# A change to a kernel

A Trainium2 kernel in raw Bass. Each change is traced through the code before it is run; then its result is given, and at the end why.

## The inputs

From the reference program:

~~~python
D_MODEL = 1024
BATCH = 1
SEQ = 1024
DEPTH = 1
DEC_BATCH = 8
DEC_SEQ = 8
PAST_LEN = 512
PAGE_SIZE = 128
DIFF_HEADS = 8
DIFF_HEAD_DIM = 64
DIFF_V_DIM = 2 * DIFF_HEAD_DIM
ROT_DIM = DIFF_HEAD_DIM // 4
ROPE_THETA = 500000.0
Q_BLOCK = 128
RET_HEADS = 4
RET_KEY_DIM = 256
RET_VALUE_DIM = 512
RET_THETA = 10000.0
RET_CHUNK = 128
FFN_HIDDEN = ((8 * D_MODEL // 3 + 255) // 256) * 256
NORM_EPS = 1e-5
NEG_INF = -1e30
DIFF_QK_W = DIFF_HEADS * 2 * DIFF_HEAD_DIM
DIFF_V_W = DIFF_HEADS * DIFF_V_DIM
RET_QK_W = RET_HEADS * RET_KEY_DIM
RET_V_W = RET_HEADS * RET_VALUE_DIM
IN_WIDTHS = (DIFF_QK_W, DIFF_QK_W, DIFF_V_W, RET_QK_W, RET_QK_W, RET_V_W, RET_V_W, D_MODEL, D_MODEL)
IN_W = sum(IN_WIDTHS)
kernel_name = "hybrid_diffattn_retention_decode_step"
F32 = jnp.float32
_drawn_inputs = setup_inputs
def setup_inputs(seed: int = 0) -> dict:
    key = jax.random.key(seed)
    ks = jax.random.split(key, 24)
    n_pages = PAST_LEN // PAGE_SIZE
    n_used = DEC_BATCH * n_pages
    n_phys = n_used + n_used // 4
    page_table = jax.random.permutation(ks[0], n_phys)[:n_used].reshape(DEC_BATCH, n_pages).astype(jnp.int32)
    def nrm(k, shape, scale):
        return scale * jax.random.normal(k, shape, F32)
    return {
        "x_prompt": nrm(ks[1], (BATCH, SEQ, D_MODEL), 1.0),
        "x_sample": nrm(ks[2], (DEC_BATCH, DEC_SEQ, D_MODEL), 1.0),
        "cache_k": nrm(ks[3], (DEPTH, n_phys, PAGE_SIZE, DIFF_HEADS, 2, DIFF_HEAD_DIM), 1.0),
        "cache_v": nrm(ks[4], (DEPTH, n_phys, PAGE_SIZE, DIFF_HEADS, DIFF_V_DIM), 1.0),
        "state_ret": nrm(ks[5], (DEPTH, DEC_BATCH, RET_HEADS, RET_KEY_DIM, RET_VALUE_DIM), 0.5),
        "page_table": page_table,
        "norm_mix_g": 1.0 + nrm(ks[6], (DEPTH, D_MODEL), 0.02),
        "w_in": nrm(ks[7], (DEPTH, D_MODEL, IN_W), D_MODEL ** -0.5),
        "b_gate": nrm(ks[8], (DEPTH, 2 * D_MODEL), 0.02),
        "lambda_q1": nrm(ks[9], (DEPTH, DIFF_HEAD_DIM), 0.1),
        "lambda_k1": nrm(ks[10], (DEPTH, DIFF_HEAD_DIM), 0.1),
        "lambda_q2": nrm(ks[11], (DEPTH, DIFF_HEAD_DIM), 0.1),
        "lambda_k2": nrm(ks[12], (DEPTH, DIFF_HEAD_DIM), 0.1),
        "subln_g": 1.0 + nrm(ks[13], (DEPTH, DIFF_V_DIM), 0.02),
        "w_pa": nrm(ks[14], (DEPTH, DIFF_V_W, D_MODEL), DIFF_V_W ** -0.5),
        "w_pb": nrm(ks[15], (DEPTH, RET_V_W, D_MODEL), RET_V_W ** -0.5),
        "w_o": nrm(ks[16], (DEPTH, D_MODEL, D_MODEL), D_MODEL ** -0.5),
        "norm_ffn_g": 1.0 + nrm(ks[17], (DEPTH, D_MODEL), 0.02),
        "w_gu": nrm(ks[18], (DEPTH, D_MODEL, 2 * FFN_HIDDEN), D_MODEL ** -0.5),
        "w_down": nrm(ks[19], (DEPTH, FFN_HIDDEN, D_MODEL), FFN_HIDDEN ** -0.5),
        "norm_final_g": 1.0 + nrm(ks[20], (D_MODEL,), 0.02),
    }
def setup_inputs(seed=0):
    import zlib
    import numpy as np
    out = dict(_drawn_inputs(seed))
    spreads = {}
    factors = {'b_gate': 8.0,
     'lambda_q1': 8.0,
     'lambda_k1': 8.0,
     'subln_g': 6.538,
     'norm_ffn_g': 4.284,
     'norm_final_g': 2.957}
    for name, (base, spread) in spreads.items():
        noise = np.random.default_rng([zlib.crc32(name.encode()), seed]).standard_normal(out[name].shape)
        drawn = base * np.exp(spread * noise) if base else spread * noise
        out[name] = __import__('jax').numpy.asarray(drawn.astype(out[name].dtype))
    for name, factor in factors.items():
        out[name] = (out[name] * factor).astype(out[name].dtype)
    return out
~~~

## The kernel

This version passes the check below. Parts that the changes do not touch are left out, as marked.

~~~python
import math
from contextlib import ExitStack
import numpy as np
import concourse.bass as bass
from concourse import mybir
F = mybir.dt.float32
R = mybir.dt.float32r
I32 = mybir.dt.int32
BF = mybir.dt.bfloat16
ALU = mybir.AluOpType
ACT = mybir.ActivationFunctionType
AX = mybir.AxisListType
D = 1024
TP = 1024
# ... lines 15 to 46 left out
W_DN = W_GU + N_GU
N_W = W_DN + 2 * len(DOWN_K)
W_NK = [KD] * W_DN + [k for k in DOWN_K for _ in range(2)]
PAIRS = FFN // 128
# ... lines 51 to 74 left out
N_OPERANDS = operand(PAIRS)
# ... lines 76 to 98 left out
        self.sem, self.n, self.i, self.per = sem, 0, None, 0
# ... lines 100 to 112 left out
def hybrid_layer(nc, x_prompt, x_sample, cache_k, cache_v, state_ret, page_table, norm_mix_g, w_in, b_gate,
# ... lines 114 to 119 left out
    sem = lambda name: ctx.enter_context(nc.semaphore(name))
# ... lines 121 to 172 left out
    psum = ctx.enter_context(nc.psum_tensor("psum", [128, 8, 512], F))
# ... lines 174 to 211 left out
    def load_half(sp, src, h, nk=KD):
        lo, hi = 4 * h, min(4 * h + 4, nk)
        mid = (lo + hi) // 2
        for a, b in ((lo, mid), (mid, hi)):
            sp.dma_start(stage[h][:, a - lo:b - lo, :], src[:, a:b, :]).then_inc(stage_loaded[h], 16)
# ... lines 217 to 244 left out
    def gpsimd_program(pool):
        def split(w, s, nk=KD, used=None, beat=None, done=None, no=None, loaded=None):
# ... lines 247 to 251 left out
            for h in range(2):
                lo, hi = 4 * h, min(4 * h + 4, nk)
                pairs = [(k, k + 1) for k in range(lo, hi)]
                pool.wait_ge(stage_loaded[h], loaded + 32)
                for a, b in pairs:
                    src = stage[h][:, a - lo:b - lo, :]
                    if beat is not None:
                        pool.wait_ge(mix_ready, beat + (8 * h + a - lo) * 13 // 16 + 1)
# ... lines 260 to 263 left out
                for a, b in pairs:
                    if beat is not None:
                        pool.wait_ge(mix_ready, beat + (8 * h + 4 + a - lo) * 13 // 16 + 1)
                    last = nc.gpsimd.tensor_tensor(w_l[s][:, a:b, :], stage[h][:, a - lo:b - lo, :],
# ... lines 268 to 303 left out
        for w in range(W_DN, N_W):
            first = {W_DN: operand(PAIRS - 1), W_DN + 1: N_OPERANDS}
            split(w, w % 2, W_NK[w], used=None if w in first else banks_before(w - 1), done=first.get(w),
# ... lines 307 to 355 left out
    def act_high_tile(act, tag, t, place, xh, xs, bs=range(2)):
        for b in bs:
            g = place(b)
            act.wait_ge(norm_banks[tag][0], g + 1)
            if t == SAMPLE:
                nc.scalar.copy(xs[:, 4 * b:4 * b + 4, 0:TS], transposed(tag, g, t))
            nc.scalar.copy(xh[:, 4 * b:4 * b + 4, t * 128:t * 128 + rows(t)],
# ... lines 363 to 432 left out
    def sp_project(sp):
# ... lines 434 to 462 left out
        def tiles(first, n, rotate, roped_before):
            with sp.Fori(first, first + n) as i:
                for j in range(2):
                    for t in range(NT):
                        if rotate:
                            store(i, j, t, (i - first) * (2 * NT) + (roped_before + NT * j + t + 1), None)
                        elif t == SAMPLE:
                            store(i, j, t, (i - first) * 2 + (roped_before + j + 1), None)
# ... lines 471 to 501 left out
    def act_project(act):
        def first_high(w, ks):
            for k in ks:
                act.wait_ge(stage_loaded[k // 4], 32 * (w + 1))
                nc.scalar.copy(w_h[w][:, k, :], stage[k // 4][:, k % 4, :]).then_inc(w_high, 1)
# ... lines 507 to 529 left out
        with act.Fori(0, W_KR // 2) as i:
            for u in range(2 * NT):
# ... lines 532 to 535 left out
                nc.scalar.copy(slot, psum[0:rows(t), g % RING, :]).then_inc(raw_ready, 1)
                if t == SAMPLE:
                    act.wait_ge(raw_ready, i * (2 * NT) + (u + 1))
                    nc.scalar.copy(edge[0:TS, 2560:3072], psum[TS:2 * TS, g % RING, :]).then_inc(half_ready, 1)
# ... lines 540 to 548 left out
    def dve_project(dve):
# ... lines 550 to 573 left out
        def combine(i, u, n_half):
            p = edge[0:TS, u % 3 * WN:(u % 3 + 1) * WN]
            dve.wait_ge(half_ready, n_half)
            return nc.vector.tensor_tensor(p, p, edge[0:TS, 2560:3072], ALU.add)
        def rotate_diff(u):
            p, t = rows(u % NT), u % NT
            slot = edge[0:p, u % 3 * WN:(u % 3 + 1) * WN].rearrange("p (g d) -> p g d", d=DHD)
            by_cos = edge[0:p, 1536:1664].rearrange("p (g d) -> p g d", d=16)
            by_sin = edge[0:p, 2048:2176].rearrange("p (g d) -> p g d", d=16)
            cos = rope_diff[0:p, t, 0, :].unsqueeze(1).to_broadcast([p, 8, 16])
            sin = rope_diff[0:p, t, 1, :].unsqueeze(1).to_broadcast([p, 8, 16])
            nc.vector.tensor_tensor(by_cos, slot[:, :, 0:16], cos, ALU.mult)
            nc.vector.tensor_tensor(by_sin[:, :, 0:8], slot[:, :, 8:16], sin[:, :, 0:8], ALU.mult)
            dstep.done(nc.vector.tensor_tensor(by_sin[:, :, 8:16], slot[:, :, 0:8], sin[:, :, 8:16], ALU.mult))
            dstep.wait(dve)
            nc.vector.tensor_tensor(slot[:, :, 0:16], by_cos, by_sin, ALU.add).then_inc(roped, 1)
        def rotations(first, n, rotate, roped_before):
            with dve.Fori(first, first + n) as i:
                dstep.loop(i - first, 2 * NT + 2)
                for u in range(2 * NT):
                    dve.wait_ge(raw_ready, i * (2 * NT) + (u + 1))
                    dve.wait_ge(roped, (i - first) * (2 * NT) + (roped_before + u))
                    if u % NT == SAMPLE:
                        dstep.done(combine(i, u, i * 2 + (u // NT + 1)))
                        dstep.wait(dve)
                    rotate(u)
                dstep.end(n)
        def copies(first, n):
            with dve.Fori(first, first + n) as i:
                for j in range(2):
                    combine(i, NT * j + SAMPLE, i * 2 + (j + 1)).then_inc(roped, 1)
        rotations(0, 2, rotate_diff, 0)
        copies(2, 1)
        dve_lambda(dve)
        dve_kr_decode(dve)
        dve_vr_attention(dve)
        dve.wait_ge(roped, 8 * NT + 6)
        dve.wait_ge(a_ready, 2 * DH)
        dve_gates(dve)
    NQ = TP // 128
    STEPS = DH * NQ
    def parts(n):
        return 2 if n % NQ >= 4 else 1
    def parts_before(n):
        return sum(parts(m) for m in range(n))
    HALF = TP // 2
    VR_UNITS = 4 * NT
    G_VR = 2 * NT * VR_I
    SB_, TB, XB, VB = 0, 4, 5, 6
    att_at = [0]
    def att_view(width):
        x = acc1[:, att_at[0]:att_at[0] + width]
        att_at[0] += width
        assert att_at[0] <= NT * D
        return x
    prob = att_view(2 * TP).rearrange("p (c n) -> p c n", c=2)
    mix = att_view(TP)
    mix_t = att_view(TP)
    k_t = [att_view(HALF) for _ in range(3)]
    k_t = [k_t[1], k_t[2], k_t[0]]
    q_t = [att_view(HALF) for _ in range(2)]
    v_in = [att_view(HALF).rearrange("p (b d) -> p b d", d=DV) for _ in range(3)]
    qk_in = [att_view(HALF).rearrange("p (b d) -> p b d", d=128) for _ in range(2)]
    o_half = [edge[:, 1536 + HALF * s:1536 + HALF * (s + 1)].rearrange("p (b d) -> p b d", d=DV) for s in range(2)]
    a_out = [gain[:, HALF * s:HALF * (s + 1)] for s in range(2)]
    causal = edge[:, 1664:1792]
    lam_in = edge[:, 1792:2048].rearrange("p (n d) -> p n d", d=DHD)
    lam_prod = edge[:, 3200:3328].rearrange("p (n d) -> p n d", d=DHD)
    causal_b = edge[:, 3072:3136].bitcast(BF)
    o_squared = edge[:, 3200:3328]
    att_const = sem("att_const")
    lam_step = sem("lam_step")
    mask_ready = sem("mask_ready")
    qk_loaded = [sem("qk_loaded0"), sem("qk_loaded1")]
    v_loaded = [sem(f"v_loaded{s}") for s in range(3)]
    x_full = sem("x_full")
    x_read = sem("x_read")
    score_full = sem("score_full")
    score_max = sem("score_max")
    score_exp = sem("score_exp")
# ... lines 654 to 659 stand in the diff
    a_ready = sem("a_ready")
    a_stored = [sem("a_stored0"), sem("a_stored1")]
    copied = sem("copied")
    X_AT = {}
    for h in range(DH):
        X_AT[h * NQ], X_AT[h * NQ + 1] = ("K", 2 * h + 1), ("Q", 2 * h + 1)
        if h:
            X_AT[h * NQ + 2] = ("O", 2 * h - 1)
        if h + 1 < DH:
            X_AT[h * NQ + 3], X_AT[h * NQ + 4] = ("Q", 2 * h + 2), ("K", 2 * h + 2)
        X_AT[h * NQ + 6] = ("O", 2 * h)
    X_LAST = ("O", 2 * DH - 1)
    X_ORDER = [("K", 0), ("Q", 0)] + [X_AT[n] for n in range(STEPS) if n in X_AT] + [X_LAST]
    X_LOADS = [x for x in X_ORDER if x[0] != "O"]
    def x_index(x):
        return X_ORDER.index(x)
    def x_bank(x):
        return SB_ if x == X_LAST else XB
    AHEAD, TAIL = 12, 6
    N_GROUPS = VR_UNITS * KD
    def groups_in(n):
        return (2, 3 if n % NQ == 0 or n % NQ == 1 and n < 6 * NQ else 2)
    def unit_beat(u):
        done = AHEAD
        if 8 * u + 8 <= done:
            return -1
        for n in range(STEPS):
            done += sum(groups_in(n))
            if 8 * u + 8 <= done:
                return n
        return STEPS
    assert AHEAD + sum(sum(groups_in(n)) for n in range(STEPS)) + TAIL == N_GROUPS
    UNITS_OF = {n: [u for u in range(VR_UNITS) if unit_beat(u) == n] for n in range(-1, STEPS + 1)}
    def sp_att_constants(sp):
        sp.dma_start(causal, c_causal).then_inc(att_const, 16)
        for n, v in enumerate((lambda_q1, lambda_q2, lambda_k1, lambda_k2)):
            sp.dma_start(lam_in[:, n, :], v[0].partition_broadcast(128)).then_inc(att_const, 16)
        with nc.allow_non_contiguous_dma(reason="one gain a partition"):
            sp.dma_start(sub_gain[:, :], subln_g[0].rearrange("(p o) -> p o", o=1)).then_inc(att_const, 16)
    def att_rows(half, col):
        h, c = divmod(half, 2)
        return proj[c * HALF:(c + 1) * HALF, col + h * 128:col + (h + 1) * 128].rearrange("(b p) d -> p b d", p=128)
    def sp_load_qk(sp, m):
        kind, half = X_LOADS[m]
        if m >= 2:
            sp.wait_ge(x_full, x_index(X_LOADS[m - 2]) + 1)
        sp.dma_start(qk_in[m % 2], att_rows(half, {"K": KA, "Q": QA}[kind])).then_inc(qk_loaded[m % 2], 16)
    def sp_load_v(sp, half):
        if half >= 3:
            sp.wait_ge(out_full, NQ * ((half - 3) // 2 + 1))
        sp.dma_start(v_in[half % 3], att_rows(half, VA)).then_inc(v_loaded[half % 3], 16)
    def sp_vr_attention(sp):
        def store_unit(u):
            i, j, t = VR_I + u // (2 * NT), u // NT, u % NT
            if t == SAMPLE:
                sp.wait_ge(roped, 8 * NT + 2 + j + 1)
            else:
                sp.wait_ge(raw_ready, G_VR + u + 1)
            sp.dma_start(proj[t * 128:t * 128 + rows(t), VR + j * WN:VR + (j + 1) * WN],
                         edge[0:rows(t), u % 3 * WN:(u % 3 + 1) * WN]).then_inc(stored[u % 3], 16)
        def store_half(half):
            h, c = divmod(half, 2)
            sp.wait_ge(a_ready, half + 1)
            sp.dma_start(a_t[h * 128:(h + 1) * 128, c * HALF:(c + 1) * HALF], a_out[half % 2]).then_inc(a_stored[half % 2], 16)
        def copy_rows(n):
            t = n // 2
            dst, dst_new, col = ((k_prompt[0, 0].rearrange("t h c d -> t (h c d)"),
                                  k_sample[0].rearrange("b t h c d -> (b t) (h c d)"), KA),
                                 (v_prompt[0, 0].rearrange("t h d -> t (h d)"),
                                  v_sample[0].rearrange("b t h d -> (b t) (h d)"), VA))[n % 2]
            out = dst_new if t == SAMPLE else dst[t * 128:(t + 1) * 128, :]
            sp.dma_start(out, proj[t * 128:t * 128 + rows(t), col:col + D]).then_inc(copied, 16)
        for m in range(2, 4):
            sp_load_qk(sp, m)
        for u in UNITS_OF[-1]:
            store_unit(u)
        m_at = {1: 4, 2: 5, 4: 6, 5: 7}
        for n in range(STEPS):
            h, j = divmod(n, NQ)
            for u in UNITS_OF[n - 1] if n else []:
# ... lines 740 to 744 left out
            if j in m_at and 4 * h + m_at[j] < len(X_LOADS):
                sp_load_qk(sp, 4 * h + m_at[j])
            if j == 0 and h:
                for half in (2 * h + 1, 2 * h + 2):
                    if half < 2 * DH:
                        sp_load_v(sp, half)
                store_half(2 * h - 2)
            if j == 4 and h:
                store_half(2 * h - 1)
            if n == 3:
                sp.wait_ge(s_norm, 5)
                sp.dma_start(a_t.rearrange("(h e) n -> e h n", e=DV)[:, :, TP:T], o_square).then_inc(s_a_stored, 16)
                sp_load_v(sp, 2)
            if n % 16 in (8, 14):
                load_w_half(sp, W_VR + n // 16 + 2, 0 if n % 16 == 8 else 1)
            if n % 3 == 2 and n // 3 < 2 * NT:
                copy_rows(n // 3)
            if n == STEPS - 3:
                sp.wait_ge(x_full, x_index(X_LOADS[-1]) + 1)
                sp_load_qk_inputs(sp, 0)
        store_half(2 * DH - 2)
        for n in (STEPS - 2, STEPS - 1, STEPS):
            for u in UNITS_OF[n]:
                if n == STEPS - 2 and u % NT == SAMPLE or n >= STEPS - 1:
                    store_unit(u)
        for s in range(3):
            sp.wait_ge(stored[s], 16 * (1 + (W_VR + 1) * NT // 3))
        sp.wait_ge(out_read, STEPS)
        sp.wait_ge(n_loaded, 32)
        sp_load_inputs(sp, 0)
        sp_load_own_rows(sp, 0)
        store_half(2 * DH - 1)
    def pe_turn(pe, x):
        kind, half = x
        if x != X_LAST:
            pe.wait_ge(x_read, x_index(x))
        if kind == "O":
            pe.wait_ge(half_normed, half + 1)
            blocks = o_half[half % 2]
        else:
            m = X_LOADS.index(x)
            pe.wait_ge(qk_loaded[m % 2], 16 * (m // 2 + 1))
            blocks = qk_in[m % 2]
        for b in range(4):
            last = nc.tensor.transpose(psum[:, x_bank(x), b * 128:(b + 1) * 128], blocks[:, b, :], ident[:, :])
        last.then_inc(x_full, 1)
    def pe_vr_attention(pe):
        groups = pe_token_groups(pe, W_VR)
        def project(n):
            for _ in range(n):
                next(groups)
        def scores(n):
            h, qb = divmod(n, NQ)
            c1 = 2 * h + (1 if qb >= 4 else 0)
            for x in (("K", c1), ("Q", c1)):
                pe.wait_ge(x_read, x_index(x) + 1)
            pe.wait_ge(score_exp, 2 * n)
            q = q_t[qb // 4]
            if n == 4:
                pe.wait_ge(s_norm, 3)
            for a in range(0, (qb + 1) * 128, 512):
                width = min(512, (qb + 1) * 128 - a)
                for c in range(2):
                    r = slice(c * DHD, (c + 1) * DHD)
                    last = nc.tensor.matmul(psum[:, SB_ + 2 * c + a // 512, 0:width], q[r, qb % 4 * 128:(qb % 4 + 1) * 128],
                                            k_t[(2 * h + a // 512) % 3][r, 0:width], start=True, stop=True)
                    if a // 512 == qb // 4:
                        last.then_inc(score_full, 1)
        def transposes(n):
            qb = n % NQ
            pe.wait_ge(out_read, n)
            if n - 1 in X_AT:
                pe.wait_ge(x_read, x_index(X_AT[n - 1]) + 1)
            pe.wait_ge(mix_ready, n + 1)
            for b in range(qb + 1):
                last = nc.tensor.transpose(psum[:, TB + b // 4, b % 4 * 128:b % 4 * 128 + 128],
                                           mix[:, b * 128:(b + 1) * 128], ident[:, :])
                if b in (3, qb) and (b == qb or parts(n) == 2):
                    last.then_inc(tr_full, 1)
        def values(n):
# ... lines 825 to 833 stand in the diff
        project(2)
        pe.wait_ge(s_out_read, DB)
        pe_turn(pe, ("K", 0))
        project(1)
        pe.wait_ge(s_norm, 1)
        nc.tensor.matmul(psum[:, SN, :], ones_sq, o_square, start=True, stop=True).then_inc(s_norm, 1)
        project(1)
        pe_turn(pe, ("Q", 0))
        project(3)
        scores(0)
        project(AHEAD - 7)
        for n in range(STEPS):
            before, behind = groups_in(n)
            if n + 1 < STEPS:
                scores(n + 1)
            project(before)
            transposes(n)
            project(behind)
            values(n)
            if n in X_AT:
                pe_turn(pe, X_AT[n])
        project(TAIL)
    def act_vr_attention(act):
        def exps(n, c):
            width = (n % NQ + 1) * 128
            act.wait_ge(score_max, 2 * n + c + 1)
            act.wait_ge(mix_ready, n)
            nc.scalar.activation(prob[:, c, 0:width],
                                 psum[:, SB_ + 2 * c:SB_ + 2 * c + 2, :].rearrange("p b n -> p (b n)")[:, 0:width],
                                 ACT.Exp, bias=neg_max[n % 2][:, c:c + 1],
                                 accum_out=sums[n % 2][:, c:c + 1]).then_inc(score_exp, 1)
        def keys(x):
            act.wait_ge(x_full, x_index(x) + 1)
            nc.scalar.copy(k_t[x[1] % 3], psum[:, XB, :]).then_inc(x_read, 1)
        def out_rows(n):
            qb, half = n % NQ, n // 4
            act.wait_ge(out_full, n + 1)
            if n % 4 == 0 and half >= 2:
                act.wait_ge(x_full, x_index(("O", half - 2)) + 1)
            nc.scalar.activation(o_half[half % 2][:, qb % 4, :], psum[:, TB, 0:DV], ACT.Copy,
                                 scale=recip[n % 2][:, 0:1])
            if n:
                act.wait_ge(out_read, n)
            nc.scalar.activation(o_squared, psum[:, TB, 0:DV], ACT.Square, scale=recip[n % 2][:, 0:1],
                                 accum_out=o_square_sum[half % 2][:, qb % 4:qb % 4 + 1]).then_inc(out_read, 1)
        keys(("K", 0))
        exps(0, 0)
        exps(0, 1)
        for u in UNITS_OF[-1]:
            act_token_unit(act, W_VR, u)
        for n in range(STEPS):
# ... lines 885 to 895 stand in the diff
                act_token_unit(act, W_VR, u)
            out_rows(n)
            if n == 1:
                act.wait_ge(s_norm, 3)
                nc.scalar.activation(o_square, o_square, ACT.Sqrt).then_inc(s_norm, 1)
            if n in X_AT and X_AT[n] == ("K", 2):
                act.wait_ge(s_a_stored, 16)
            if n in X_AT and X_AT[n][0] == "K":
                keys(X_AT[n])
        for u in UNITS_OF[STEPS]:
            act_token_unit(act, W_VR, u)
    def act_att_constants(act):
        act.wait_ge(att_const, 96)
        nc.scalar.copy(causal_b, causal).then_inc(mask_ready, 1)
        act.wait_ge(lam_step, 1)
        nc.scalar.activation(lam_exp[:, :], lam_sum[:, :], ACT.Exp).then_inc(lam_step, 1)
    def dve_att_constants(dve):
        dve.wait_ge(att_const, 96)
        dstep.done(nc.vector.tensor_tensor(lam_prod, lam_in[:, 0:2, :], lam_in[:, 2:4, :], ALU.mult))
        dstep.wait(dve)
        nc.vector.tensor_reduce(lam_sum[:, :], lam_prod, AX.X, ALU.add).then_inc(lam_step, 1)
    def dve_lambda(dve):
        dve.wait_ge(lam_step, 2)
        dstep.done(nc.vector.tensor_tensor(neg_lam[:, :], lam_exp[:, 1:2], lam_exp[:, 0:1], ALU.subtract))
        dstep.wait(dve)
        dstep.done(nc.vector.tensor_scalar(neg_lam[:, :], neg_lam[:, :], -LAM_INIT, None, ALU.add))
        dstep.done(nc.vector.tensor_scalar(sub_gain[:, :], sub_gain[:, :], 1.0 - LAM_INIT, None, ALU.mult))
        dstep.wait(dve)
    def dve_vr_attention(dve):
        def mask(n, c):
            qb = n % NQ
            diagonal = psum[:, SB_ + 2 * c + qb // 4, qb % 4 * 128:qb % 4 * 128 + 128]
            dve.wait_ge(score_full, 2 * n + c + 1)
            dstep.done(nc.vector.tensor_tensor(diagonal, diagonal, causal_b, ALU.add))
            dstep.wait(dve)
        def maxima(n, c):
            mask(n, c)
            width = (n % NQ + 1) * 128
            flat = psum[:, SB_ + 2 * c:SB_ + 2 * c + 2, :].rearrange("p b n -> p (b n)")
            nc.vector.tensor_reduce(neg_max[n % 2][:, c:c + 1], flat[:, 0:width], AX.X, ALU.max,
                                    negate=True).then_inc(score_max, 1)
        def weights(n):
            s, width = n % 2, (n % NQ + 1) * 128
            dve.wait_ge(score_exp, 2 * n + 2)
            if n >= 2:
                dve.wait_ge(out_read, n - 1)
            dstep.done(nc.vector.reciprocal(recip[s][:, :], sums[s][:, :]))
            dstep.wait(dve)
            dstep.done(nc.vector.scalar_tensor_tensor(coef[:, :], sums[s][:, 0:1], recip[s][:, 1:2], neg_lam[:, :],
                                                      ALU.mult, ALU.mult))
            dstep.wait(dve)
# ... lines 947 to 952 stand in the diff
        def outputs(x):
            half = x[1]
            dve.wait_ge(x_full, x_index(x) + 1)
            if half >= 2:
                dve.wait_ge(a_stored[half % 2], 16 * (half // 2))
            nc.vector.tensor_scalar(a_out[half % 2], psum[:, x_bank(x), :], sub_gain[:, :], None, ALU.mult).then_inc(x_read, 1)
            dve.wait_ge(x_read, x_index(x) + 1)
            dve.sem_inc(a_ready, 1)
        def norm_begin(half):
            v, y, z = o_var[:, :], o_rstd[:, :], o_newton[:, :]
            dve.wait_ge(out_read, 4 * half + 4)
            dstep.done(nc.vector.tensor_scalar(v, o_square_sum[half % 2][:, :], 1.0 / DV, EPS, ALU.mult, ALU.add))
            dstep.wait(dve)
            dstep.done(nc.vector.tensor_scalar(o_seed[:, :], v.bitcast(I32), 1, None, ALU.logical_shift_right))
            dstep.wait(dve)
            dstep.done(nc.vector.tensor_scalar(y.bitcast(I32), o_seed[:, :], -1.0, float(0x5f3759df), ALU.mult, ALU.add))
            dstep.wait(dve)
            newton_step(v, y, z, -3.0)
        def newton_step(v, y, z, c):
            dstep.done(nc.vector.tensor_tensor(z, y, y, ALU.mult))
            dstep.wait(dve)
            dstep.done(nc.vector.tensor_tensor(z, z, v, ALU.mult))
            dstep.wait(dve)
            dstep.done(nc.vector.scalar_tensor_tensor(y, z, c, y, ALU.add, ALU.mult))
            dstep.wait(dve)
        def norm_end(half):
            v, y, z, o = o_var[:, :], o_rstd[:, :], o_newton[:, :], o_half[half % 2]
            newton_step(v, y, z, -12.0)
            newton_step(v, y, z, -768.0)
            nc.vector.scalar_tensor_tensor(o, o, -1.0 / 8192.0, y.unsqueeze(2).to_broadcast([128, 4, DV]), ALU.mult,
                                           ALU.mult).then_inc(half_normed, 1)
        def combine_unit(u):
            p = edge[0:TS, u % 3 * WN:(u % 3 + 1) * WN]
            dve.wait_ge(half_ready, 2 * VR_I + u // NT + 1)
            nc.vector.tensor_tensor(p, p, edge[0:TS, 2560:3072], ALU.add).then_inc(roped, 1)
        dve_kr_variance(dve)
        queries(("Q", 0))
        dve.wait_ge(mask_ready, 1)
        maxima(0, 0)
        maxima(0, 1)
        for n in range(STEPS):
            weights(n)
            if n - 1 in X_AT:
                x = X_AT[n - 1]
                if x[0] == "Q":
                    queries(x)
                elif x[0] == "O":
                    outputs(x)
            for u in UNITS_OF[n - 1]:
                if u % NT == SAMPLE:
                    combine_unit(u)
# ... lines 1004 to 1009 stand in the diff
                norm_begin(n // 4 - 1)
            if n % 4 == 1 and n > 1:
                norm_end(n // 4 - 1)
        norm_begin(2 * DH - 1)
        norm_end(2 * DH - 1)
        for n in (STEPS - 1, STEPS):
            for u in UNITS_OF[n]:
                if u % NT == SAMPLE:
                    combine_unit(u)
        outputs(X_LAST)
    W_KR, W_VR = 6, 10
    G_KR = NT * W_KR
    DEC_AHEAD, DEC_BEAT = 8, 35
    assert DEC_AHEAD + DEC_BEAT * DB == VR_UNITS * KD
    ST, SN, PT_, BM, BQ = 0, 1, 2, 4, 5
    PAGES_OUT = NPG + 1
    ring = [acc1[:, D * s:D * (s + 1)] for s in range(4)]
    q_new, k_new = acc1[0:TS, 8192:8192 + D], acc1[0:TS, 4096:4096 + D]
    ones_sq = acc1[:, 2048:2176]
    o_square = acc1[:, 4096:4608].rearrange("p (h t) -> p h t", h=DH)
    q_new_t = acc1[:, 4608:5120].rearrange("p (h t) -> p h t", h=DH)
    k_new_t = acc1[:, 5120:5632].rearrange("p (h t) -> p h t", h=DH)
    s_prob = acc1[:, 5632:5632 + PAST + DS]
    q_wide = acc1[:, 6152:6440]
    s_comb = acc1[:, 6440:6504]
    comb = acc1[:, 6504:6578]
    s_mix_t = acc1[:, 6656:6976].rearrange("p (b n) -> p b n", n=TS)
    pages = acc1[0:1, 6976:6976 + DB * NPG].bitcast(I32)
    o_rows = acc1[:, 7168:7424]
    o_new = acc1[:, 7680:8192].rearrange("p (h t) -> p h t", h=DH)
    page_t = [acc1[:, 8192 + 512 * s:8192 + 512 * (s + 1)] for s in range(2)]
    v_own = gain[0:DS, 0:D]
    rope_flat = rope_diff[:, :, :, :].rearrange("p t s d -> p (t s d)")
    rope_cos = [acc1[:, 7424 + 128 * s:7424 + 128 * (s + 1)] for s in range(2)]
    rope_sin = [rope_flat[:, 128 * s:128 * (s + 1)] for s in range(2)]
    new_loaded = sem("new_loaded")
    vo_loaded = sem("vo_loaded")
    rope_loaded = [sem("rope_loaded0"), sem("rope_loaded1")]
    pg_loaded = [sem(f"pg_loaded{s}") for s in range(4)]
    new_full = sem("new_full")
    new_t_ready = [sem("new_k_ready"), sem("new_q_ready")]
    wide_ready = sem("wide_ready")
    page_full = sem("page_full")
    page_ready = sem("page_ready")
    half_scored = sem("half_scored")
    s_full = sem("s_full")
    s_max = sem("s_max")
    s_exp = sem("s_exp")
    s_comb_ready = sem("s_comb_ready")
    s_mix_full = sem("s_mix_full")
    s_mix_ready = sem("s_mix_ready")
    s_out_full = sem("s_out_full")
    s_out_read = sem("s_out_read")
    s_rows_ready = sem("s_rows_ready")
    s_out_t_full = sem("s_out_t_full")
    s_norm = sem("s_norm")
    s_a_stored = sem("s_a_stored")
    def dec_kg(s):
        return DEC_AHEAD + DEC_BEAT * s
    class Beside:
        def __init__(self, steps):
            self.steps = steps
            self.at = next(steps, None)
        def to(self, kg):
            while self.at is not None and self.at < kg:
                self.at = next(self.steps, None)
    def pe_token_groups(pe, w0):
        for u in range(VR_UNITS):
            w, t, g = w0 + u // NT, u % NT, NT * w0 + u
            if u >= 2 or w0 != W_KR:
                pe.wait_ge(bank_free, RING + g - 1)
            for k in range(KD):
                if t == 0 and k % 4 == 0:
                    pe.wait_ge(w_split, split_count(w, k // 4))
                at, s = slice(t * 128, t * 128 + 128), w % 2
                if t == SAMPLE:
                    passes = ((xs_hl1[:, k, :], w_h), (xs_hl1[:, k, :], w_l))
                else:
                    passes = ((xt_h1[:, k, at], w_h), (xt_l1[:, k, at], w_h), (xt_h1[:, k, at], w_l))
                for n, (x, wt) in enumerate(passes):
# ... lines 1090 to 1094 left out
    def act_token_unit(act, w0, u):
# ... lines 1096 to 1098 left out
        nc.scalar.copy(edge[0:rows(t), u % 3 * WN:(u % 3 + 1) * WN],
                       psum[0:rows(t), VB + u % 2, :]).then_inc(raw_ready, 1)
        act.wait_ge(raw_ready, g + 1)
        if t == SAMPLE:
            act.wait_ge(roped, 4 * NT + 2 + u // NT * NT if w0 == W_KR else 8 * NT + 2 + u // NT)
            nc.scalar.copy(edge[0:TS, 2560:3072], psum[TS:2 * TS, VB + u % 2, :]).then_inc(half_ready, 1)
# ... lines 1105 to 1262 left out
    def act_kr_decode(act):
# ... lines 1264 to 1267 left out
        def page(s, p):
            for e in range(2):
                act.wait_ge(page_full, 8 * s + 2 * p + e + 1)
                act.wait_ge(half_scored, max(8 * s + 2 * p + e - 1, 0))
                nc.scalar.copy(page_t[e], psum[:, PT_ + e, :]).then_inc(page_ready, 1)
        act.wait_ge(new_full, 1)
        nc.scalar.copy(k_new_t, psum[:, 0, :].rearrange("p (h t) -> p h t", h=DH)).then_inc(new_t_ready[0], 1)
        beside = Beside(unit_steps())
        for s in range(DB):
# ... lines 1277 to 1288 left out
            nc.scalar.copy(s_mix_t[:, 0:NPG, :], psum[:, BM, 0:NPG * TS].rearrange("p (b n) -> p b n", b=NPG))
            nc.scalar.copy(s_mix_t[0:DS, NPG, :], psum[0:DS, BM, NPG * TS:(NPG + 1) * TS]).then_inc(s_mix_ready, 1)
# ... lines 1291 to 1293 left out
            nc.scalar.copy(o_rows, psum[:, BQ, 0:256]).then_inc(s_rows_ready, 1)
# ... lines 1295 to 1392 left out
        width = math.prod(shape)
# ... lines 1394 to 1818 left out
    def act_gates(act):
        def sample_piece(row, x):
            g, r = divmod(row, 4)
            i, m = divmod(row, 8)
            if (m, x) == (0, 14):
# ... lines 1824 to 1827 left out
                nc.scalar.copy(nqk_t, psum[:, BN, 0:2 * KT * TS].rearrange("p (k n) -> p k n", n=TS)).then_inc(nt_read, 1)
# ... lines 1829 to 1832 left out
            if (m, x) == (1, 9):
                act.wait_ge(nr_full, 2 * i + 1)
                act.wait_ge(nrr_full, i)
                nc.scalar.copy(nr_rows, psum[:, BA, :]).then_inc(nr_read, 1)
# ... lines 1837 to 1839 left out
        def unit(q):
# ... lines 1841 to 1843 left out
            if row < 16:
# ... lines 1845 to 1850 left out
                nc.scalar.copy(edge[:, row % 2 * T + a:row % 2 * T + a + width],
# ... lines 1852 to 1879 left out
        def chunk_t(c):
            act.wait_ge(rt_full, c + 1)
            act.wait_ge(ro_full, c)
            nc.scalar.copy(qk_t, psum[:, BT, :].rearrange("p (k n) -> p k n", n=128)).then_inc(rt_read, 1)
# ... lines 1884 to 1889 left out
        def values_high(c):
            act.wait_ge(rv_loaded, 16 * (c + 1))
            act.wait_ge(kv_split, 4 * c + 2)
            nc.scalar.copy(rv_high, rv_in).then_inc(kv_split, 1)
# ... lines 1894 to 2160 left out
    def act_refill(act, q, k):
# ... lines 2162 to 2166 left out
        if q < N_MERGE:
            act.wait_ge(xin_loaded[n % 3], 16 * (n // 3 + 1))
            nc.scalar.copy(xt_h2[:, k, :], refill_source(q, n)).then_inc(xh_ready, 1)
        else:
            act.wait_ge(merged, (N_MERGE - 1) * UNITS + k + 1)
            nc.scalar.copy(xs_hl2[:, k, 0:TS], m_t[:, k, TP:T])
            nc.scalar.copy(xt_h2[:, k, 0:TP], m_t[:, k, 0:TP]).then_inc(xh_ready, 1)
# ... lines 2174 to 2375 left out
    def act_half(act, g, n):
        act.wait_ge(bank_full, g + 1)
        nc.scalar.copy(edge[0:TS, 2560:3072], psum[TS:2 * TS, g % RING, :]).then_inc(half_ready, 1)
        act.wait_ge(half_ready, n)
    def act_finish(act):
# ... lines 2381 to 2384 left out
        def high_operand(q):
# ... lines 2386 to 2396 left out
            nc.scalar.copy(op_h(o), op_source(n, name)).then_inc(op_high, 1)
        def high_sums(k):
            act.wait_ge(t_step, 3 * k + 1)
            for t in range(1, 5):
                last = nc.scalar.copy(t_piece(t, k, False), t_sum(t, k))
# ... lines 2402 to 2424 left out
        def first_product(n):
            act.wait_ge(op_done, operand(n, "A11") + 1)
            act.wait_ge(v_done, v_step(n - 1, "h" if plain(n - 1) else "g2"))
            nc.scalar.copy(halves(part_a), both(n, "A11")).then_inc(s_done, 1)
# ... lines 2429 to 2449 left out
        def high(c, t):
# ... lines 2451 to 2457 left out
            nc.scalar.copy(dst, xin(n, nk * rows(t)).rearrange("p (k n) -> p k n", k=nk)).then_inc(xh_ready, 1)
        act.wait_ge(v_done, v_step(PAIRS - 2, "h"))
        for c, (a, width) in enumerate(CHUNKS):
# ... lines 2461 to 2638 left out
        for c, (a, width) in enumerate(CHUNKS):
# ... lines 2640 to 2666 left out
    def finish_rows(dve, t, parts=1):
        for n in range(parts):
            at = slice(n * D // parts, (n + 1) * D // parts)
# ... lines 2670 to 2754 left out
~~~

## The check

Each version is built for the chip and then run in the instruction-level simulator with its race detector on. The run must end, and the outputs must be finite and agree with the reference within bounds. A version can fail by a data race, a semaphore race, a deadlock, NaN or inf, wrong values, a read of memory that it has not written, or a refusal by the build. The simulator fills memory that was never written with NaN and refuses most reads of bytes that still belong to an earlier tile. The race detector takes semaphore waits and drains, with what follows from them, as order. Queue order serves between TensorE's matmuls and transposes, except in the row-tile case below; on another engine it does not order a compute instruction's write after an earlier compute instruction's read, whatever the distance. It also counts as data races, when nothing orders them, two engines on one PSUM bank and 32-partition quadrant, reads included; two matmuls from different row tiles of one tiling mode into one bank and quadrant; and two Pool instructions in which different Q7 cores both read or both write the same 16 partitions, the cores being counted from each operand's start partition. A wait on an engine's compute instruction covers its earlier compute instructions. Most reads of SBUF or PSUM bytes last written under another tensor's name are refused, padding included.

## Change 1, to the kernel above

~~~diff
--- before.py
+++ after.py
@@ -654,6 +654,7 @@
     mix_ready = sem("mix_ready")
     tr_full = sem("tr_full")
     mix_t_ready = sem("mix_t_ready")
+    second_ready = sem("second_ready")
     out_full = sem("out_full")
     out_read = sem("out_read")
     half_normed = sem("half_normed")
@@ -825,9 +826,10 @@
             h, qb = divmod(n, NQ)
             for half in (2 * h, 2 * h + 1) if qb == 4 else (2 * h,) if qb == 0 else ():
                 pe.wait_ge(v_loaded[half % 3], 16 * (half // 3 + 1))
+            pe.wait_ge(mix_t_ready, n + 1)
             for b in range(qb + 1):
-                if b % 4 == 0:
-                    pe.wait_ge(mix_t_ready, parts_before(n) + b // 4 + 1)
+                if b == 4:
+                    pe.wait_ge(second_ready, parts_before(n + 1) - (n + 1))
                 last = nc.tensor.matmul(psum[:, TB, 0:DV], mix_t[:, b * 128:(b + 1) * 128],
                                         v_in[(2 * h + b // 4) % 3][:, b % 4, :], start=b == 0, stop=b == qb)
             last.then_inc(out_full, 1)
@@ -885,11 +887,10 @@
             width = (n % NQ + 1) * 128
             if n + 1 < STEPS:
                 exps(n + 1, 0)
+            act.wait_ge(tr_full, parts_before(n) + 1)
             act.wait_ge(out_full, n)
-            for part in range(parts(n)):
-                act.wait_ge(tr_full, parts_before(n) + part + 1)
-                lo, hi = 512 * part, min(512 * (part + 1), width)
-                nc.scalar.copy(mix_t[:, lo:hi], psum[:, TB + part, 0:hi - lo]).then_inc(mix_t_ready, 1)
+            first = min(512, width)
+            nc.scalar.copy(mix_t[:, 0:first], psum[:, TB, 0:first]).then_inc(mix_t_ready, 1)
             if n + 1 < STEPS:
                 exps(n + 1, 1)
             for u in UNITS_OF[n]:
@@ -947,6 +948,11 @@
             dve.wait_ge(tr_full, parts_before(n))
             nc.vector.scalar_tensor_tensor(mix[:, 0:width], prob[:, 1, 0:width], coef[:, :], prob[:, 0, 0:width],
                                            ALU.mult, ALU.add).then_inc(mix_ready, 1)
+        def second_turned(n):
+            width = (n % NQ + 1) * 128
+            dve.wait_ge(out_full, n)
+            dve.wait_ge(tr_full, parts_before(n + 1))
+            nc.vector.tensor_copy(mix_t[:, 512:width], psum[:, TB + 1, 0:width - 512]).then_inc(second_ready, 1)
         def queries(x):
             dve.wait_ge(x_full, x_index(x) + 1)
             nc.vector.tensor_scalar(q_t[x[1] % 2], psum[:, XB, :], DHD ** -0.5, None, ALU.mult).then_inc(x_read, 1)
@@ -1004,6 +1010,8 @@
             if n + 1 < STEPS:
                 maxima(n + 1, 0)
                 maxima(n + 1, 1)
+            if parts(n) == 2:
+                second_turned(n)
             if n == 2:
                 dve_kr_normalise(dve)
             if n % 4 == 0 and n:
~~~

### Trace

1. The diff, hunk by hunk.
 - Hunk 1 adds one semaphore, `second_ready`.
 - Hunk 2 (PE, `values`) replaces per-part waits on `mix_t_ready` with one wait for n + 1, plus a wait on `second_ready` before the b == 4 matmul. It touches `mix_t` and bank 4.
 - Hunk 3 (ACT) keeps only the copy of bank 4 into `mix_t[:, 0:first]`, with one increment per step. The wait on the second `tr_full` part goes.
 - Hunk 4 (DVE) defines `second_turned(n)`, copying bank TB + 1 = 5 into `mix_t[:, 512:width]`.
 - Hunk 5 calls it after `maxima(n + 1, 1)` when `parts(n) == 2`.

2. Counts. `transposes` increments `tr_full` at b == qb, and also at b == 3 when parts is 2.
 - n = 0..3 give 1..4. n = 4 gives 5 (b = 3) and 6 (b = 4). n = 7 gives 11 and 12.
 - ACT waits `parts_before(n) + 1`: 1 at n = 0, 5 at n = 4, 11 at n = 7. Each is the end of the bank 4 part.
 - DVE waits `parts_before(n + 1)`: 6 at n = 4, 12 at n = 7, 96 at n = 63. Each is the end of the bank 5 part.
 - PE waits `second_ready` for `parts_before(n + 1) - (n + 1)`: 6 - 5 = 1 at n = 4, 12 - 8 = 4 at n = 7, 18 - 13 = 5 at n = 12, 96 - 64 = 32 at n = 63. DVE increments once at each such step, 32 in all.
 - `mix_t_ready` now rises once per step, matching n + 1.
 The counts agree. Each of the two semaphores has one incrementing engine in the printed lines, so no foreign increment can meet a wait.

3. Is `mix_t[:, 512:width]` overwritten while PE reads it? The last readers are the matmuls of an earlier `values`. `second_turned(n)` has `dve.wait_ge(out_full, n)`, and `last.then_inc(out_full, 1)` sits on the final matmul of each step. The Trainium skill's TensorE page says matmuls complete in program order, so out_full = n covers `values(n - 1)` whole. ACT writes columns 0:512 only, disjoint from the DVE range, and still waits `out_full` n. At n = 4, width is 640 and DVE writes 512:640, which the b = 4 matmul reads. At n = 7 it writes 512:1024 for b = 4..7, all behind the wait at b == 4. The overwrite suspicion closes on `out_full`.

4. What owned those bytes before the first DVE write, at n = 4? `prob` takes acc1 columns 0:2048, `mix` 2048:3072 and `mix_t` 3072:4096, so the range is inside 3584:4096, formerly `ring[3]` of the decode phase. PE issues its decode work before this stage, and `out_full` 4 lies after it. DVE's own earlier accesses are behind `mix_ready`, which PE waited on before `transposes(3)`, hence before out_full 4. ACT's earlier accesses are behind `mix_t_ready` 4, which PE awaited in `values(3)`. Any page load PE consumed was awaited by PE. The details of the decode reads are left out, but the chain has the same `out_full` root as the removed ACT copy.

5. Bank 5 is also XB, so who else uses it around the DVE read?
 - Before: `transposes(n)` waits `x_read` for `X_AT[n - 1]`, so an ACT `keys` or a DVE `queries`/`outputs` read has ended. For n = 5 that is X_AT[4]. For n = 6, X_AT[5] is absent and X_AT[4] was already awaited at 5. For n = 7 it is X_AT[6].
 - After: `pe_turn(pe, X_AT[n])` follows `values(n)`, which at qb >= 4 waits `second_ready`. At n = 4 and n = 6 the turn into bank 5 therefore follows the DVE copy. At n = 5, the next bank 5 writer is `transposes(6)`, also after `values(5)`.
 - ACT `keys(X_AT[4])` waits `x_full` of that turn, which follows the same wait, so ACT and DVE do not share bank 5.
 - During: PE writes bank 4 in `values(n)` and banks 6 and 7 in `project`. Scores use 0..3.
 The bank 5 question closes on `pe.wait_ge(second_ready, ...)`.

6. Bank 4. ACT reads it after the b = 3 transpose (or b = qb for short rows) while PE may still write b = 4..7 into bank 5, a different bank. `values(n)` writes bank 4 from b = 0 only after `mix_t_ready` n + 1. `out_rows(n)` reads after out_full n + 1, and `transposes(n + 1)` waits out_read n + 1. No overlap.

7. What leaned on ACT's removed second `tr_full` wait? The write of `mix` at n + 1 has its own `dve.wait_ge(tr_full, parts_before(n))` form, which covers all transposes of the step before. `prob` is guarded by `mix_ready` in `exps`. `o_half` and `o_squared` follow `out_full`, which is after every transpose of that step. Nothing printed is left bare. Swapping the order of ACT's two waits changes only where it stops.

8. Can DVE's new stop close a cycle? Take n = 4, h = 0. DVE in step 4: `weights(4)` gives mix_ready 5, `queries(("Q", 2))` serves X_AT[3], then `maxima(5, 0)`, `maxima(5, 1)`, then the stop for out_full 4 and tr_full 6.
 - PE in step 4: `scores(5)` needs score_exp 10, that is `exps(4, 1)`, done in ACT's step 3. Then `transposes(4)` needs out_read 4 (ACT step 3), x_read of X_AT[3] (DVE, before the stop) and mix_ready 5 (before the stop). Then `values(4)` needs mix_t_ready 5 and second_ready 1.
 - ACT in step 4: `exps(5, 0)` needs score_max 11 and mix_ready 5, both before the stop. The copy needs tr_full 5. `exps(5, 1)` needs score_max 12, also before the stop.
 No arrow leads from `transposes(4)` to DVE work after the stop.

9. The `project(before)` groups ahead of `transposes(n)` may wait `bank_free`, fed by ACT units. ACT finishes the units of steps up to n - 1 before its step n. Its SAMPLE unit waits `roped` for the previous column's combine, nine units earlier; `combine_unit` for `UNITS_OF[n - 1]` stands before the new stop. The inside of `act_token_unit` and some SP lines are left out. A slot reused after three units goes back 24 groups, about five steps, so that combine is also long past.

10. O turns. `pe_turn` of ("O", 2h) at 8h + 6 needs `norm_end` at DVE step 8h + 5, which follows `second_turned(8h + 5)`. That one needs only `transposes(8h + 5)`, earlier on PE. At 8h + 7, `outputs(x)` for X_AT[8h + 6] runs before the stop, and `transposes(8h + 7)` needs exactly it. `norm_begin` at n = 8h + 4 wants out_read n, from `out_rows(n - 1)`. At n = 63 there are no maxima; the copy needs tr_full 96, and `norm_begin(2 * DH - 1)` then waits out_read 64. All of it advances.

11. Legality and neighbours. `tensor_copy` from fp32 PSUM to SBUF on DVE is allowed, with one PSUM input. It reads 128 to 512 columns of one bank, all written by the step's transposes, so no unwritten bytes and no overrun. Neighbouring DVE instructions (`maxima` on banks 0..3, `norm_begin` on small sums, the next `weights` on `prob` and `mix`) touch neither bank 5 nor `mix_t`. Values are an fp32 copy as before. One more semaphore is taken against the 256 on the core, of which some are reserved; the total cannot be formed from the printed lines.

12. The end of the phase. SP's `wait_ge(out_read, STEPS)` before reloading comes after `values(63)`, which read `mix_t` after second_ready 32. The DVE write and the bank 5 read are both behind it.

13. Weighing. No fault was met. The riskiest new access is the DVE read of bank 5, shared with the X turns; it is closed by the `second_ready` wait inside `values(n)` and the `x_read` wait in `transposes(n)`. The remaining doubt is in lines left out and the semaphore total. The forecast is a pass.

Verdict before the run: it passes the check (chance of passing: 91 in 100).

### Result

The version passed the check. It also gave the right result on a Trainium2 chip.

## Why change 1 passed

A near version deadlocked:

~~~text
DeadlockException: Deadlock detected!
simulate(): machine quiescent with 20 timeline(s) still parked — deadlock:
  core 0 I-19853: parked on SemWait { wait: SyncWait { sync_type: semaphore, id: 160, ant_name: Some("out_full"), wait_mode: sem_ge_imm, wait_value: Some(5), wait_reg: None }, receive_overhead_ns: 8 }
  core 0 I-2059: parked on SemWait { wait: SyncWait { sync_type: semaphore, id: 151, ant_name: Some("x_full"), wait_mode: sem_ge_imm, wait_value: Some(6), wait_reg: None }, receive_overhead_ns: 0 }
[cut]
~~~

From that version to this one:

~~~diff
--- before.py
+++ after.py
@@ -830,5 +830,5 @@
             for b in range(qb + 1):
                 if b == 4:
-                    pe.wait_ge(second_ready, parts_before(n + 1) - n)
+                    pe.wait_ge(second_ready, parts_before(n + 1) - (n + 1))
                 last = nc.tensor.matmul(psum[:, TB, 0:DV], mix_t[:, b * 128:(b + 1) * 128],
                                         v_in[(2 * h + b // 4) % 3][:, b % 4, :], start=b == 0, stop=b == qb)
~~~

The easiest place to break is the count at b == 4 in `values(n)`. `second_turned` runs only where `parts(n) == 2`, once a step, so by step n `second_ready` can reach `parts_before(n + 1) - (n + 1)`: 6 - 5 = 1 at n = 4, 12 - 8 = 4 at n = 7, 96 - 64 = 32 at n = 63. The line asks for exactly that. It also holds PE back from the next turn into bank 5 until DVE has read it.

The near version subtracted n, so at n = 4 it asked for 2 with only one increment available. DVE's second comes from `second_turned(5)`, which needs `out_full` 5, the increment that closes `values(4)`: a cycle. The message fits. `out_full` 5 is likely ACT in `out_rows(4)`, waiting for n + 1. `x_full` 6 is the turn of ("K", 2), index 5 in `X_ORDER`, issued after `values(4)`; the waiter is likely SP in `sp_load_qk(sp, 7)`. The printed part does not show PE's own wait.

The deciding rule comes from the code: a wait may ask only for increments whose producers do not need what follows the wait. The reverse overwrite closes on `dve.wait_ge(out_full, n)`, with matmuls completing in program order by the Trainium skill's TensorE page.

The trace in hindsight. The forecast was right. Step 2 decided it: its values 1, 4, 5 and 32 for `second_ready` recount correctly, and step 8 shows that DVE reaches its copy at n = 4 without needing anything behind PE's wait. Step 5 closes bank 5 on both sides. One side figure in step 9 is off: "24 groups, about five steps" should be nearer six, since eight steps issue 34 groups at most, 4.25 a step, and 24 / 4.25 is about 5.6. Nothing hangs on it. Steps 4 and 9 leaned partly on left-out decode, SP and unit lines, and step 11 left the semaphore total open. The pass settles these for the build and simulator; the correct chip run is separate evidence.

To carry over. When part of a copy moves to another engine with a semaphore raised only on some steps, recompute the wait's target at the first such step and check that the producer can reach it before anything behind the wait; then check the other users of the bank it reads.
